# A change to a kernel

A Trainium2 kernel in raw Bass. Each change is traced through the code before it is run; then its result is given, and at the end why.

## The inputs

From the reference program:

~~~python
D_MODEL = 1024
BATCH = 1
SEQ = 1024
DEPTH = 2
N_HEADS = D_MODEL // 128
QK_NOPE_DIM = 64
QK_ROPE_DIM = 32
QK_HEAD_DIM = QK_NOPE_DIM + QK_ROPE_DIM
V_HEAD_DIM = 64
ATTN_WIDTH = N_HEADS * V_HEAD_DIM
Q_LORA_RANK = D_MODEL // 4
KV_LORA_RANK = D_MODEL // 4
ROPE_THETA = 10000.0
Q_BLOCK = 128
FOURIER_WIDTH = D_MODEL // 2
FOURIER_GROUP_DIM = 128
N_FOURIER_GROUPS = FOURIER_WIDTH // FOURIER_GROUP_DIM
N_BRANCHES = 2
NORM_EPS = 1e-6
IN_WIDTH = (Q_LORA_RANK + KV_LORA_RANK + QK_ROPE_DIM + ATTN_WIDTH
            + 2 * FOURIER_WIDTH + N_BRANCHES * D_MODEL)
DEPTH_2 = 1
D_MIX = D_MODEL
ATT_HEADS = 8
ATT_HEAD_DIM = 64
ATT_WIDTH = ATT_HEADS * ATT_HEAD_DIM
KV_LATENT = 128
IDX_HEADS = 8
IDX_DIM = 32
TOPK_MAX = 256
SSM_WIDTH = D_MIX - ATT_WIDTH
GROUP_CH = 16
N_GROUPS = SSM_WIDTH // GROUP_CH
STATE = 64
DT_MIN = 0.001
DT_MAX = 0.1
LN_EPS = 1e-5
RMS_EPS = 1e-6
DEEPNORM_ALPHA = (2 * DEPTH_2) ** 0.25
DEEPNORM_BETA = (8 * DEPTH_2) ** -0.25
def setup_inputs(seed=0):
    out = dict(first_inputs(seed))
    for name, value in second_inputs(seed + 1).items():
        if name != "x":
            out[name + "_2"] = value
    return out
def setup_inputs(seed=0):
    import zlib
    import numpy as np
    out = dict(_drawn_inputs(seed))
    spreads = {}
    factors = {'norm_g': 4.479,
     'q_latent_g': 8.0,
     'kv_latent_g': 8.0,
     'w_uq': 3.597,
     'w_ukv': 3.25,
     'q_head_g': 8.0,
     'k_head_g': 8.0,
     'w_attn_proj': 3.245,
     'b_merge': 8.0,
     'kv_norm_g_2': 8.0,
     'w_uk_2': 3.288,
     'w_uv_2': 2.678,
     'log_dt_2': 64.0,
     'a_re_2': 64.0,
     'a_im_2': 64.0,
     'b_re_2': 64.0,
     'b_im_2': 64.0,
     'c_re_2': 64.0,
     'c_im_2': 64.0,
     'b_glu_2': 64.0,
     'ln_b_2': 5.699}
    for name, (base, spread) in spreads.items():
        noise = np.random.default_rng([zlib.crc32(name.encode()), seed]).standard_normal(out[name].shape)
        drawn = base * np.exp(spread * noise) if base else spread * noise
        out[name] = __import__('jax').numpy.asarray(drawn.astype(out[name].dtype))
    for name, factor in factors.items():
        out[name] = (out[name] * factor).astype(out[name].dtype)
    return out
~~~

## The kernel

This version passes the check below. Parts that the changes do not touch are left out, as marked.

~~~python
from contextlib import ExitStack
import numpy as np
import concourse.bass as bass
from concourse import mybir
ALU = mybir.AluOpType
ACT = mybir.ActivationFunctionType
AX = mybir.AxisListType
F32 = mybir.dt.float32
F32R = mybir.dt.float32r
P = 128
S = 1024
D = 1024
NT = S // P
KD = D // P
L = 2
H = 8
QL = KVL = 256
NOPE, ROPE, VD = 64, 32, 64
QK = NOPE + ROPE
HR = ROPE // 2
AW = H * VD
FW = 512
FG = FW // P
QF = S // 4
DF = QF + 1
EPS = 1e-6
C_PE, C_ZA, C_U, C_ZF = 512, 544, 1056, 1568
C_GA, C_GF = 2080, 3104
H_ACT = 6
N_SPLIT = 8 + 2 * KD
UNITS = H * NT
N_ROWS = KD + 4 + 2 * KD
ROUND = [1 + 2 * NT, 2 * NT, 8, NT, 4 * NT, NT + 1, 8, 0, 8, 8, 8 * KD, 2 * NT]
FIXED = [UNITS // 2, 0, UNITS // 2, 0, UNITS + 1, UNITS + 1, H + 1, 4 * H - 2]
CHUNKS = [(3, "c"), (1, "u"), (2, "up"), (1, "dft"), (1, "zf"), (1, "za")]
CHUNKS += [(4, f"gate{m}") for m in range(KD)] + [(1, "out0"), (1, "out1")]
W_SLOTS = 2
C_COLS = QL + KVL + ROPE
W_DMAS = [sum(n for n, _ in CHUNKS[s::W_SLOTS]) for s in range(W_SLOTS)]
W_TAKES = [sum(n > 0 for n, _ in CHUNKS[s::W_SLOTS]) for s in range(W_SLOTS)]
KVC = 128
IH, ID = 8, 32
TOPK = 256
CH, NG, NST = 16, 32, 64
SW = CH * NG
CL = 8
NC = S // CL
NPAIR = NG // 2
HP = NPAIR // 4
ALPHA = 2 ** 0.25
LN_EPS = 1e-5
MASKED = -3.0e38
TAKEN = -3.4e38
C2_C, C2_GA, C2_U, C2_GS = 512, 936, 1448, 1960
NIDX = C2_GA - C2_C
S5_LOADS = 4 + 2
LATE = [(t, h) for t in (1, 2, 3) for h in range(H)]
LATE += [(t, h) for t in (4, 5, 6) for h in (1, 3, 5, 6, 7) for _ in range(2)]
START = [("x", 0)] + [s for t in range(NT - 1) for s in (("x", t + 1), ("c", t))] + [("c", NT - 1)]
def start_banks(i):
    return (1 + 2 * i) % 8, (2 + 2 * i) % 8
def qk_steps(h):
    return [1, 2, 3, 5] if h == 1 else [NT * (h - 1) + n for n in (-1, 1, 3, 5)]
QK_TURNS = {u: (h, i) for h in range(1, H) for i, u in enumerate(qk_steps(h))}
def turn_bank(h, i):
    return 4 + i if h == 0 else 7
Y_LAST = [6, 6, 2, 3, 4, 5, 6, 7]
def y_parts(m):
    return [(0, 8)] if m < 3 else [(0, 2), (m, 8)] if m < 7 else [(7, 8)]
def y_back(m):
    return 2 * max(0, m - 2) + 2 * (m == 7)
class Banks:
    def __init__(self, full, free):
        self.full, self.free = full, free
        self.n = [1] * 8
    def count(self, b):
        return self.n[b]
    def take(self, b):
        self.n[b] += 1
        return self.n[b] - 1
    def skip(self, n):
        for i in range(n):
            self.n[i % 8] += 1
class Steps:
    def __init__(self, eng, sem):
        self.eng, self.sem, self.n = eng, sem, 0
    def done(self, ins):
        ins.then_inc(self.sem, 1)
        self.n += 1
    def wait(self):
        self.eng.wait_ge(self.sem, self.n)
    def link(self, ins):
        self.done(ins)
        self.wait()
def build(nc, a, out):
    with ExitStack() as ctx:
        def sb(name, shape, dt=F32):
            return ctx.enter_context(nc.sbuf_tensor(name, shape, dt))
        def sb2(name, rounded, shape):
            with nc.sbuf_tensor(name, shape, F32) as plain:
                pass
            return plain, sb(rounded, shape, F32R)
        def sem(name):
            return ctx.enter_context(nc.semaphore(name))
        PS = ctx.enter_context(nc.psum_tensor("PS", [P, 8, 512], F32))
        hT, hHi = sb2("hT", "hHi", [P, KD, S])
        R0, uHi = sb2("R0", "uHi", [P, 8, 1024])
        R1, hLo = sb2("R1", "hLo", [P, 8, 1024])
        R2a, R2aR = sb2("R2a", "R2aR", [P, 4, 1024])
        R2b, R2bR = sb2("R2b", "R2bR", [P, 4, 1024])
        R3a, R3aR = sb2("R3a", "R3aR", [P, 4, 1024])
        R3b, R3bR = sb2("R3b", "R3bR", [P, 4, 1024])
        W, WR = sb2("W", "WR", [P, W_SLOTS, KD * C_COLS])
        ident = sb("ident", [P, P])
        dft_d = sb("dft_d", [P, 2 * P])
        u_mid = sb("u_mid", [P, FG, P])
        cosT = sb("cosT", [P, NT, HR])
        sinT = sb("sinT", [P, NT, HR])
        eps = sb("eps", [P, 1])
        rows = sb("rows", [P, P])
        pT = sb("pT", [P, N_ROWS])
        gq = sb("gq", [P, QK])
        gk = sb("gk", [P, QK])
        ssx = sb("ssx", [P, NT])
        rsx = sb("rsx", [P, NT])
        ssc = sb("ssc", [P, 2 * NT])
        ssh = sb("ssh", [P, 2, NT, H])
        rsh = sb("rsh", [P, 2, NT, H])
        kpe = sb("kpe", [P, NT, ROPE])
        kro = sb("kro", [P, NT, ROPE])
        rt = sb("rt", [P, 4, NT, HR])
        rtp = sb("rtp", [P, 4, NT, HR])
        negm = sb("negm", [P, UNITS])
        sums = sb("sums", [P, 2 * UNITS])
        rsum, rinv = sums[:, 0:UNITS], sums[:, UNITS:2 * UNITS]
        mark = sb("mark", [P, 1])
        epsl = sb("epsl", [P, 1])
        x1 = R1
        xn = [R2a[:, t, :] if t < 4 else R2b[:, t - 4, :] for t in range(NT)]
# ... lines 140 to 144 left out
        V = R3a[:, :, :].rearrange("p a b -> p (a b)").rearrange("p (j c) -> p j c", j=NT)
# ... lines 146 to 157 left out
        PT = [R2b[:, 2, :], R2b[:, 3, :]]
# ... lines 159 to 164 left out
        mT = R0
        yLo = [R2aR[:, k, :] for k in range(4)] + [R3bR[:, k, :] for k in range(4)]
        yHi = [R3aR[:, 2 + j, :] if j < 2 else uHi[:, j, :] for j in range(8)]
        hTmp = [R3aR[:, 2 * (k % 2), :] if k < 4 else R3aR[:, k - 4, :] for k in range(KD)]
        uwHi = [R3bR[:, 2 * i, :].rearrange("p (k c) -> p k c", k=8) for i in range(2)]
        uwLo = [R3bR[:, 2 * i + 1, :].rearrange("p (k c) -> p k c", k=8) for i in range(2)]
        mTmp = [R3aR[:, 2 + i, :] for i in range(2)]
        mHi, mLo = uHi, hHi
# ... lines 173 to 176 left out
        sg = R3a[:, :, :].rearrange("p a b -> p (a b)").rearrange("p (i c) -> p i c", c=512)
        def flat(t):
            return t[:, :, :].rearrange("p a b -> p (a b)")
        r3a, r3b, r2b, hTf = flat(R3a), flat(R3b), flat(R2b), flat(hT)
        xT = hT
        sel, at = [], 0
# ... lines 183 to 194 left out
        U = r0[:, 0:4096].rearrange("p (j c) -> p j c", j=CL)
        U4 = r0[:, 0:4096].rearrange("p (g j c) -> p g j c", g=NG, j=CL)
        Y = U
        UT = r0[:, 4096:8192].rearrange("p (g c) -> p g c", g=NG)
        yT = r0[:, 4096:8192].rearrange("p (k s) -> p k s", k=4)
        y2Hi, y2Lo = uHi[:, 0:4, :], uHi[:, 4:8, :]
        gluHi = [R3bR[:, 2 + i // 2, (i % 2) * 512:(i % 2 + 1) * 512].rearrange("p (k c) -> p k c", k=4)
                 for i in range(4)]
        def glu_weights(w, i):
            m = 4 * (i % 2) + i // 2
            return w[:, 1, 0:4096].rearrange("p (k c) -> p k c", k=4)[:, :, m * P:(m + 1) * P]
# ... lines 206 to 211 left out
        CT = flat(u_mid).rearrange("p (i q c) -> p i q c", i=2, q=NPAIR)
        Bb = rt[:, :, :, :].rearrange("p a b c -> p (a b c)").rearrange("p (i q c) -> p i q c", i=2, q=NPAIR)
        Braw = r3b[:, 1728:2240].rearrange("p (i q c) -> p i q c", i=2, q=NPAIR)
        s5c = gk[:, 0:3 * NPAIR].rearrange("p (i q) -> p i q", i=3)
        apow = kpe[:, :, :].rearrange("p a b -> p (a b)").rearrange("p (i q j) -> p i q j", i=2, q=NPAIR)
        def part(t, lo, f, n=1024):
            return t[:, lo + n * (f % 2):lo + n * (f % 2) + n]
        G = [part(r3b, 0, f).rearrange("p (i q j c) -> p i q j c", i=2, q=HP, j=CL) for f in range(2)]
        st_ = [part(r3b, 0, f).rearrange("p (i q c) -> p i q c", i=2, q=HP) for f in range(2)]
        M1 = [part(r3b, 2048, f).rearrange("p (i q c) -> p i q c", i=2, q=HP) for f in range(2)]
        X = M1
        K16 = [R1[0:CH, 6 + f, :].rearrange("p (g c) -> p g c", g=2 * HP) for f in range(2)]
        rot = [part(r3a, 0, f).rearrange("p (i q c) -> p i q c", i=2, q=HP) for f in range(2)]
        TT = [part(r3a, 2048, f).rearrange("p (g c) -> p g c", g=2 * HP) for f in range(2)]
        ca_re = [part(r2b, 3072, f, 512).rearrange("p (q i c) -> p q i c", q=HP, i=CL) for f in range(2)]
        ca_ni = [x.rearrange("p (q i c) -> p q i c", q=HP, i=CL) for x in
                 (r2a[:, 3584:4096], rtp[:, :, :, :].rearrange("p a b c -> p (a b c)"))]
        mix = R1
        DT = rinv[0:CH, 0:NG]
        dtmp = kro[0:CH, 0:2 * HP, 0:CH]
        vb = [r3b[:, 0:512], r3b[:, 512:1024]]
        gb = [r3b[:, 1024:1536], r3b[:, 1536:2048]]
        kvg = sinT[:, :, :].rearrange("p a b -> p (a b)")
        qT2 = R3a
        wuk = r2b[:, 3072:3584]
        wukT = CT.rearrange("p i q c -> p (i q c)").rearrange("p (m c) -> p m c", m=4)
        wuv = Bb.rearrange("p i q c -> p (i q c)").rearrange("p (h d) -> p h d", h=H)
        qlT = R0
        Pb2 = [r3b[:, 0:1024], r3b[:, 1024:2048]]
        xt = [r3b[:, 2048:3072], r3b[:, 3072:4096]]
        lng, lnb = r3a[:, 0:1024], r3a[:, 1024:2048]
        att = [r3a[:, 2048:2560], r3a[:, 2560:3072]]
        olT = [r3a[:, 3072:3584], r3a[:, 3584:4096]]
        PT2 = [hTf[:, i * 4096:(i + 1) * 4096].rearrange("p (k c) -> p k c", k=NT) for i in range(2)]
        tri = dft_d[:, 0:P]
        ki4 = r3b[:, 2304:2304 + KD * 4 * ID].rearrange("p (k c) -> p k c", k=KD)
        xres = nc.dram_tensor("xres", (S, D), F32, kind="Internal").ap()
        rsums = nc.dram_tensor("rsums", (H, S), F32, kind="Internal").ap()
        full = [sem(f"bank_full{b}") for b in range(8)]
        free = [sem(f"bank_free{b}") for b in range(8)]
        w_in_slot = [sem(f"w_loaded{s}") for s in range(W_SLOTS)]
        w_used = [sem(f"w_used{s}") for s in range(W_SLOTS)]
        s_const = sem("constants_loaded")
        s_xin = [sem(f"x_loaded{t}") for t in range(NT)]
        s_par = sem("parameters_loaded")
        s_xsave = sem("x_saved")
        s_xback = sem("x_reloaded")
        s_init = sem("memsets_done")
        s_std = sem("x_std_ready")
        s_xn = sem("x_normed")
        s_cn = sem("c_normed")
        s_half = sem("folded_once")
        s_fold = sem("folded_twice")
        s_odd = sem("odd_part_copied")
# ... lines 266 to 336 left out
        def unit_chunk(c):
            return 4 + c // 4 if c < 8 else 6 + (c - 8) // 2
        def loaded(eng, l, i):
            s = i % W_SLOTS
            eng.wait_ge(w_in_slot[s], 16 * (l * W_DMAS[s] + sum(n for n, _ in CHUNKS[s:i + 1:W_SLOTS])))
            return s
        def w_tile(eng, l, i, m):
            s = loaded(eng, l, i)
            return W[:, s, 0:4096].rearrange("p (k c) -> p k c", k=8)[:, :, m * P:(m + 1) * P]
        def w_row(eng, l, i, k):
            return W[:, loaded(eng, l, i), k * 512:(k + 1) * 512]
        def unit_weights(eng, l, c):
            if c < 8:
                return w_tile(eng, l, unit_chunk(c), c % 4)
            s = loaded(eng, l, unit_chunk(c))
            return W[:, s, (c % 2) * 1024:(c % 2 + 1) * 1024].rearrange("p (k c) -> p k c", k=8)
        def y_weights(w, l, m, lo, hi):
            return w[:, (6 + m) % W_SLOTS, 2048 + lo * P:2048 + hi * P]
        def y_weights_hi(l, m, lo, hi):
            return WR[:, (6 + m) % W_SLOTS, 3072 + lo * P:3072 + hi * P]
        marks = {}
        block = ctx.enter_context(nc.Block())
        @block.tensor
        def _(pe):
            bk = Banks(full, free)
            pe.wait_ge(s_const, 64)
            pe.wait_ge(s_init, 3)
            def begin(b):
                pe.wait_ge(free[b], bk.take(b))
                return PS[:, b, :]
            def weights(l, i):
                s = i % W_SLOTS
                pe.wait_ge(w_in_slot[s], 16 * (l * W_DMAS[s] + sum(n for n, _ in CHUNKS[s:i + 1:W_SLOTS])))
                return W[:, s, :]
            def k_of(slot):
                return slot[:, 0:4096].rearrange("p (k c) -> p k c", k=8)
            for l in range(L):
                pe.wait_ge(s_par, 96 * l + 96)
                b0 = begin(0)
                pe.transpose(b0[:, 0:P], rows[:, :], ident[:, :]).then_inc(full[0], 1)
                hT_free = []
                for i, (what, t) in enumerate(START):
                    b = start_banks(i)
                    if what == "x":
                        pe.wait_ge(s_xn, l * NT + t + 1)
                        for j in range(2):
                            o = begin(b[j])
                            for k in range(4):
                                f = 4 * j + k
                                mm = pe.transpose(o[:, k * P:(k + 1) * P], xn[t][:, f * P:(f + 1) * P], ident[:, :])
                            mm.then_inc(full[b[j]], 1)
                        hT_free.append((b[1], bk.count(b[1])))
# ... lines 389 to 415 left out
                for t in range(NT):
                    pe.wait_ge(s_cn, l * NT + t + 1)
                    o = begin(t % 8)
                    for k in range(4):
                        mm = pe.transpose(o[:, k * P:(k + 1) * P], c_tok[:, t, k * P:(k + 1) * P], ident[:, :])
                        if t == k == 0:
                            mm.then_inc(w_used[1], 1)
# ... lines 423 to 473 left out
                def qk_turn(h, i):
                    pe.wait_ge(s_stage, l * 2 * H + 2 * h + i // 2 + 1)
                    b = turn_bank(h, i)
                    o = begin(b)
                    for j in range(4):
                        t = 4 * (i % 2) + j
                        mm = pe.transpose(o[:, j * P:(j + 1) * P], stage[:, i // 2, t, :], ident[:, :])
                        if h == i == j == 0:
                            mm.then_inc(w_used[1], 1)
                    mm.then_inc(full[b], 1)
# ... lines 484 to 499 left out
                def p_turn(u):
                    pe.wait_ge(free[2 * (u % 2)], bk.count(2 * (u % 2)))
                    for j in range(2):
                        o = begin(4 + j)
                        for k in range(4):
                            c = 4 * j + k
                            mm = pe.transpose(o[:, k * P:(k + 1) * P], Pb[u % 2][:, c * P:(c + 1) * P], ident[:, :])
                        mm.then_inc(full[4 + j], 1)
                    pt_count.append((bk.count(4), bk.count(5)))
# ... lines 509 to 534 left out
                def follows(c):
                    return 0 < c <= 8 or c % 2 == 1
# ... lines 537 to 560 left out
                o = begin(7)
                pe.transpose(o[:, 0:P], sums[:, :], ident[:, :]).then_inc(full[7], 1)
                for c in range(1, 8):
                    for n in range(2):
# ... lines 565 to 620 left out
            def weights2(i):
                sl = i % W_SLOTS
                pe.wait_ge(w_in_slot[sl], 16 * (L * W_DMAS[sl] + i // W_SLOTS + (3 if sl == 0 else 1)))
                return W[:, sl, :]
            pe.wait_ge(s_xnew, L + 1)
            for t in range(NT):
                for j in range(2):
                    b = (2 * t + j) % 8
                    o = begin(b)
                    for k in range(4):
                        f = 4 * j + k
                        mm = pe.transpose(o[:, k * P:(k + 1) * P], x1[:, t, f * P:(f + 1) * P], ident[:, :])
                    mm.then_inc(full[b], 1)
            x_done = [bk.count(b) for b in range(8)]
# ... lines 635 to 637 left out
            for i in range(3):
                pe.transpose(o[:, i * NPAIR:(i + 1) * NPAIR], prow[0:NPAIR, i, :], ident[0:NPAIR, 0:NPAIR])
            pe.transpose(o[0:CH, 64:64 + NG], drow, ident[0:NG, 0:NG])
            pe.transpose(o[:, P:P + KD], rows[0:KD, :], ident[0:KD, 0:KD]).then_inc(full[0], 1)
            wi = weights2(0)[:, 0:KD * NIDX].rearrange("p (k c) -> p k c", k=KD)
            for b in range(8):
# ... lines 644 to 664 left out
            for i in range(2):
                b = (7 + i) % 8
                o = begin(b)
                for k in range(4):
                    mm = pe.transpose(o[:, k * P:(k + 1) * P], craw[:, 4 * i + k, :], ident[:, :])
                mm.then_inc(full[b], 1)
            marks["C"] = (bk.count(7), bk.count(0))
            def gates(i, last, tiles=range(4)):
                wz = k_of(weights2(i))
                for m in tiles:
                    for n in range(2):
                        b = 2 * m + n
                        o = begin(b)
                        for k in range(KD):
                            mm = pe.matmul(o, wz[:, k, m * P:(m + 1) * P], xT[:, k, n * 512:(n + 1) * 512],
                                           start=(k == 0), stop=(k == 7))
                            if m == n == k == 0 and last is not None:
                                mm.then_inc(w_used[last], 1)
                        mm.then_inc(full[b], 1)
            m1_free = {}
            def s5_kernel(f):
# ... lines 686 to 688 left out
                for i in range(2):
                    o = begin(i)
                    for q in range(HP):
                        mm = pe.transpose(o[:, q * P:(q + 1) * P], G[p][:, i, q, :, :], ident[:, :])
                    mm.then_inc(full[i], 1)
                m1_free[f] = bk.count(1)
# ... lines 695 to 708 left out
            def s5_states(f):
                p = f % 2
                pe.wait_ge(free[1], m1_free[f])
                for i in range(2):
                    o = begin(4 + i)
                    for q in range(HP):
                        for hh in range(2):
                            mm = pe.matmul(o[hh * NST:(hh + 1) * NST, q * NC:(q + 1) * NC],
                                           M1[p][:, i, q, hh * NST:(hh + 1) * NST], UT[:, 2 * (f * HP + q) + hh, :],
                                           start=True, stop=True)
                    mm.then_inc(full[4 + i], 1)
                marks["states", f] = bk.count(5)
# ... lines 721 to 757 left out
            for j in range(2):
                o = begin(j)
                for k in range(4):
                    t = 4 * j + k
                    pe.wait_ge(s2_c, t + 1)
                    mm = pe.transpose(o[:, k * P:(k + 1) * P], c2[:, t, :], ident[:, :])
                mm.then_inc(full[j], 1)
            wu = k_of(weights2(1))
# ... lines 766 to 772 left out
            for b in range(8):
                o = begin(b)
                for k in range(4):
                    g = 4 * b + k
                    mm = pe.transpose(o[:, k * P:(k + 1) * P], r0[:, g * P:(g + 1) * P], ident[:, :])
                    if b == k == 0:
                        mm.then_inc(w_used[1], 1)
# ... lines 780 to 797 left out
            for i in range(CL):
                o = begin(i)
                for k in range(4):
                    mm = pe.transpose(o[:, k * P:(k + 1) * P], Y[:, i, k * P:(k + 1) * P], ident[:, :])
                    if i == k == 0:
                        mm.then_inc(w_used[1], 1)
# ... lines 804 to 825 left out
            for m in range(4):
                mm = pe.transpose(o[:, m * P:(m + 1) * P], wuk[:, m * P:(m + 1) * P], ident[:, :])
                if m == 0:
                    mm.then_inc(w_used[1], 1)
# ... lines 830 to 838 left out
                    pe.matmul(o, wukT[r_, h // 2, :], qT2[r_, h // 2, n * 512:(n + 1) * 512],
                              start=True, stop=True).then_inc(full[b], 1)
            marks["qlat"] = bk.count(0)
            marks["attention"] = list(bk.n)
            def scores2(u):
                t, h = u // H, u % H
                b = 2 * (u % 2)
                if t in (0, 4):
                    pe.wait_ge(free[ql_free[h, t // 4][0]], ql_free[h, t // 4][1])
                if t == 4 and h < 2:
                    pe.wait_ge(free[b + 1], bk.count(b + 1))
                begin(b)
                w = (t + 1) * P
                for n in range((w + 511) // 512):
                    mm = pe.matmul(PS[:, b + n, 0:min(512, w - 512 * n)], qlT[:, h, t * P:(t + 1) * P],
                                   c2T[:, n * 512:min(w, n * 512 + 512)], start=True, stop=True)
                mm.then_inc(full[b], 1)
            def p_turn2(u):
                t = u // H
                pe.wait_ge(free[2 * (u % 2)], bk.count(2 * (u % 2)))
                for j in range(2):
                    if 4 * j > t:
                        continue
                    o = begin(4 + j)
                    for c in range(4 * j, min(4 * j + 4, t + 1)):
                        mm = pe.transpose(o[:, (c % 4) * P:(c % 4 + 1) * P], Pb2[u % 2][:, c * P:(c + 1) * P], ident[:, :])
                    mm.then_inc(full[4 + j], 1)
                pt2[u] = (bk.count(4), bk.count(5))
            def latent_out(t, hg):
                u = H * t + 4 * hg + 3
                pe.wait_ge(free[4], pt2[u][0])
                pe.wait_ge(free[5], pt2[u][1])
                o = begin(6)
                for k in range(t + 1):
                    mm = pe.matmul(o, c2[:, k, :], PT2[hg][:, k, :], start=(k == 0), stop=(k == t))
                mm.then_inc(full[6], 1)
                ol_free[hg] = bk.count(6)
            def att_out(t):
                o = begin(7)
                if t == 0:
                    pe.wait_ge(s2_wv, 16)
                pe.wait_ge(free[6], ol_free[1])
                for h in range(H):
                    mm = pe.matmul(o[:, h * VD:(h + 1) * VD], olT[h // 4][:, (h % 4) * P:(h % 4 + 1) * P], wuv[:, h, :],
                                   start=True, stop=True)
                mm.then_inc(full[7], 1)
            def att_turn(t):
                pe.wait_ge(free[7], bk.count(7))
                o = begin(6)
                for k in range(4):
                    mm = pe.transpose(o[:, k * P:(k + 1) * P], att[t % 2][:, k * P:(k + 1) * P], ident[:, :])
                mm.then_inc(full[6], 1)
                turn_free[0] = bk.count(6)
            def out_half(t, n, half):
                if (n, half) == (1, 0):
                    pe.wait_ge(free[6], turn_free[0])
                    if t == 0:
                        pe.wait_ge(s2_glu, 8)
                wo = k_of(weights2(6 + n)) if t == half == 0 else k_of(W[:, n, :])
                o = begin(6 + n) if half == 0 else PS[:, 6 + n, :]
                for k in range(4 * half, 4 * half + 4):
                    mm = pe.matmul(o, mix[:, k, t * P:(t + 1) * P], wo[:, k, :], start=(k == 0), stop=(k == 7))
                if half == 1:
                    mm.then_inc(full[6 + n], 1)
            pt2, ol_free, turn_free = {}, {}, {}
            scores2(0)
            for u in range(H * NT):
                t, h = u // H, u % H
                if u + 1 < H * NT:
                    scores2(u + 1)
                if h == 5:
                    latent_out(t, 0)
                if t >= 1:
                    if h == 1:
                        latent_out(t - 1, 1)
                    if h == 2:
                        att_out(t - 1)
                    if h == 3:
                        att_turn(t - 1)
                    if h >= 4:
                        out_half(t - 1, 1 - (h - 4) // 2, h % 2)
                p_turn2(u)
            latent_out(NT - 1, 1)
            att_out(NT - 1)
            att_turn(NT - 1)
            for i in range(4):
                out_half(NT - 1, 1 - i // 2, i % 2)
        @block.sync
        def _(sp):
            sp.dma_start(ident[:, :], a["c_ident"]).then_inc(s_const, 16)
            sp.dma_start(dft_d[:, :], a["c_dft_d"]).then_inc(s_const, 16)
            sp.dma_start(cosT[:, :, :], a["c_cos"].rearrange("(t p) c -> p t c", p=P)).then_inc(s_const, 16)
            sp.dma_start(sinT[:, :, :], a["c_sin"].rearrange("(t p) c -> p t c", p=P)).then_inc(s_const, 16)
            def parameters(l):
                for dst, name, n in [(0, "norm_g", KD), (KD, "q_latent_g", 2), (KD + 2, "kv_latent_g", 2)]:
                    sp.dma_start(rows[dst:dst + n, :], a[name][l].rearrange("(k p) -> k p", p=P)).then_inc(s_par, 16)
                sp.dma_start(rows[KD + 4:N_ROWS, :],
                             a["b_merge"][l].rearrange("b (k p) -> (b k) p", p=P)).then_inc(s_par, 16)
                sp.dma_start(gq[:, :], a["q_head_g"][l].partition_broadcast(P)).then_inc(s_par, 16)
                sp.dma_start(gk[:, :], a["k_head_g"][l].partition_broadcast(P)).then_inc(s_par, 16)
            def chunk(l, i):
                n, name = CHUNKS[i]
                if n == 0:
                    return
                s = i % W_SLOTS
                takes = 1 + l * W_TAKES[s] + sum(c[0] > 0 for c in CHUNKS[s:i:W_SLOTS])
                sp.wait_ge(w_used[s], takes)
                slot = W[:, s, 0:4096]
                k512 = slot.rearrange("p (k c) -> p k c", k=8)
                def load(dst, src):
                    sp.dma_start(dst, src).then_inc(w_in_slot[s], 16)
                def win(c0, w=512):
                    return a["w_in"][l, :, c0:c0 + w].rearrange("(k p) c -> p k c", p=P)
                if name == "c":
                    c = W[:, s, :].rearrange("p (k c) -> p k c", k=8)
# ... lines 954 to 1006 left out
            def small(dst, src, q):
                sp.dma_start(dst, src).then_inc(q, 16)
            def load2(i, srcs):
                sl = i % W_SLOTS
                sp.wait_ge(w_used[sl], 1 + L * W_TAKES[sl] + i // W_SLOTS)
                for dst, src in srcs(W[:, sl, 0:4096]):
                    sp.dma_start(dst, src).then_inc(w_in_slot[sl], 16)
            def cols(c0, w):
                return lambda slot: [(slot[:, 0:KD * w].rearrange("p (k c) -> p k c", k=KD),
                                      a["w_in_2"][0, :, c0:c0 + w].rearrange("(k p) c -> p k c", p=P))]
# ... lines 1017 to 1023 left out
            def idx_cols(slot):
                dst = slot[:, 0:KD * NIDX].rearrange("p (k c) -> p k c", k=KD)
                parts, at_ = [], 0
                for c0, w in ((0, KVC), (KVC + IH * ID + ID, IH), (KVC, IH * ID + ID)):
                    parts.append((dst[:, :, at_:at_ + w], a["w_in_2"][0, :, C2_C + c0:C2_C + c0 + w]
                                  .rearrange("(k p) c -> p k c", p=P)))
                    at_ += w
                return parts
# ... lines 1032 to 1056 left out
            for n in range(2):
                load2(6 + n, lambda slot, n=n: [(slot.rearrange("p (k c) -> p k c", k=KD),
                      a["w_out_2"][0, :, n * 512:(n + 1) * 512].rearrange("(k p) c -> p k c", p=P))])
            sp.wait_ge(full[0], marks["qlat"])
            small(lng, a["ln_g_2"][0].partition_broadcast(P), s2_ln)
            small(lnb, a["ln_b_2"][0].partition_broadcast(P), s2_ln)
            sp.wait_ge(s_xsave, 16 * (L + 1))
            for t in range(NT):
                if t >= 2:
                    sp.wait_ge(s2_od[t % 2], 16 * (t // 2))
                small(xt[t % 2], xres[t * P:(t + 1) * P, :], s2_xt[t % 2])
                if t >= 1:
                    sp.wait_ge(s2_o, t)
                    small(out[0, (t - 1) * P:t * P, :], xt[(t - 1) % 2], s2_od[(t - 1) % 2])
            sp.wait_ge(s2_o, NT)
            small(out[0, (NT - 1) * P:, :], xt[(NT - 1) % 2], s2_od[(NT - 1) % 2])
            for i in range(2):
                sp.wait_ge(s2_od[i], 16 * (NT // 2))
        @block.scalar
        def _(act):
            bk = Banks(full, free)
            st = Steps(act, s_act)
            for t in range(NT):
                act.dma_start(x1[:, t, :], a["x"][0, t * P:(t + 1) * P, :]).then_inc(s_xin[t], 16)
            act.wait_ge(s_init, 3)
            def arrive(b):
                act.wait_ge(full[b], bk.take(b) + 1)
                return PS[:, b, :]
            for l in range(L):
                def x_std(t):
                    act.wait_ge(s_xin[t], 16)
                    act.wait_ge(free[t], x_done[t])
                    st.link(act.activation(xn[t], x1[:, t, :], ACT.Square, accum_out=ssx[:, t:t + 1]))
                    act.activation(ssx[:, t:t + 1], ssx[:, t:t + 1], ACT.Sqrt, bias=eps[:, :], scale=1.0 / D
                                   ).then_inc(s_std, 1)
                def rounded_for_u(k):
                    act.activation(uHi[:, k, :], hT[:, k, :], ACT.Copy).then_inc(s_uhi, 1)
                def u_weights(m):
                    if m >= 2:
                        act.wait_ge(s_uwdone, l * 3 + m - 1)
                    act.activation(uwHi[m % 2], w_tile(act, l, 1, m), ACT.Copy).then_inc(s_uwhi, 1)
                x_done = [bk.count(t) for t in range(NT)]
                for t in range(3):
                    x_std(t)
                bk.take(0)
                for i, (what, t) in enumerate(START):
                    b = start_banks(i)
                    if what == "x":
                        for j in range(2):
                            bk.take(b[j])
                        if t == NT - 1:
# ... lines 1108 to 1163 left out
                def qk_copy(h, i):
                    o = arrive(turn_bank(h, i))
                    dst = qkT[h % 2][i // 2]
                    act.activation(dst[:, (i % 2) * 512:(i % 2 + 1) * 512], o, ACT.Copy
                                   ).then_inc(s_qkT, 1)
                def round_h(k):
                    act.activation(hTmp[k], hT[:, k, :], ACT.Copy).then_inc(s_hhi, 1)
                def in_place(k):
                    act.wait_ge(s_hlo, l * KD + k + 1)
                    act.activation(hHi[:, k, :], hT[:, k, :], ACT.Copy).then_inc(s_hin[0], 1)
                def round_weights(c):
                    w = unit_weights(act, l, c)
                    if c >= 2:
                        act.wait_ge(s_wdone, l * N_SPLIT + c - 1)
                    act.activation(wHi[c % 2], w, ACT.Copy).then_inc(s_whi, 1)
# ... lines 1179 to 1261 left out
            def flat_bank(b, lo, hi):
                return PS[:, b:b + 2, :].rearrange("p a c -> p (a c)")[:, lo:hi]
# ... lines 1264 to 1300 left out
            def silu_gates(k0, banks=range(8)):
                for b in banks:
                    o = arrive(b)
                    act.activation(mix[:, k0 + b // 2, (b % 2) * 512:(b % 2 + 1) * 512], o, ACT.Silu
                                   ).then_inc(free[b], 1)
            def s5_kernel(f):
                p = f % 2
                for i in range(2):
                    o = arrive(i)
                    act.activation(M1[p][:, i], o.rearrange("p (q c) -> p q c", q=HP), ACT.Copy).then_inc(free[i], 1)
                for i in range(2):
                    o = arrive(2 + i)
                    act.activation(K16[p][:, i:2 * HP:2, :], o[0:CH, :].rearrange("p (g c) -> p g c", g=HP), ACT.Copy
                                   ).then_inc(free[2 + i], 1)
            def s5_states(f):
                p = f % 2
                act.wait_ge(s2_R, f // 2 + 1)
                for i in range(2):
                    o = arrive(4 + i)
                    act.activation(st_[p][:, i], o.rearrange("p (q c) -> p q c", q=HP), ACT.Copy
                                   ).then_inc(free[4 + i], 1)
            def s5_outputs(f):
                for i in range(2):
                    o = arrive(6 + i)
                    g0 = 2 * HP * f
                    y = Y[:, :, g0 * CH:(g0 + 2 * HP) * CH].rearrange("p i (q h c) -> p h q i c", q=HP, h=2)
                    act.activation(y[:, i], o.rearrange("p (q i c) -> p q i c", q=HP, i=CL), ACT.Gelu_apprx_tanh
                                   ).then_inc(free[6 + i], 1)
# ... lines 1329 to 1361 left out
            def glu_round(i):
                act.activation(gluHi[i % 4], glu_weights(W, i), ACT.Copy).then_inc(s2_gwhi, 1)
# ... lines 1364 to 1395 left out
            def latent_copy(hg):
                o = arrive(6)
                act.activation(olT[hg], o, ACT.Copy).then_inc(free[6], 1)
            def ln_std(t):
                act.wait_ge(s2_r, t + 1)
                st.link(act.activation(r2b[:, 3072:4096], xt[t % 2], ACT.Square, accum_out=rsx[:, t:t + 1]))
                act.activation(rsx[:, t:t + 1], rsx[:, t:t + 1], ACT.Sqrt, bias=epsl[:, :], scale=1.0 / D
                               ).then_inc(s2_sq, 1)
            for u in range(H * NT):
# ... lines 1405 to 1417 left out
                w = (t + 1) * P
                act.activation(Pb2[u % 2][:, 0:w], Pb2[u % 2][:, 0:w], ACT.Exp, scale=-1.0,
                               bias=negm[:, u:u + 1], accum_out=rsum[:, u:u + 1]).then_inc(free[b], 1)
                if h == 5:
# ... lines 1422 to 1426 left out
                if t >= 1 and h == 3:
                    bk.take(6)
                if t >= 1 and h == 5:
                    bk.take(7)
                if t >= 1 and h == 7:
                    bk.take(6)
                if t >= 2 and h == 2:
                    ln_std(t - 2)
            bk.take(4)
            o = arrive(5)
            act.activation(PT2[1][:, 4:8, 3 * P:4 * P], o.rearrange("p (k c) -> p k c", k=4), ACT.Copy
                           ).then_inc(free[5], 1)
            latent_copy(1)
            ln_std(NT - 2)
            ln_std(NT - 1)
        @block.vector
        def _(dve):
            bk = Banks(full, free)
            st = Steps(dve, s_dve)
            for q in (*full, *free, *w_used, s_xnew):
                dve.sem_inc(q, 1)
            dve.memset(eps[:, :], EPS).then_inc(s_init, 1)
            dve.memset(rows[:, :], 0.0).then_inc(s_init, 1)
            dve.memset(u_mid[:, :, :], 0.0).then_inc(s_init, 1)
            dve.wait_ge(s_init, 3)
            dve.wait_ge(s_const, 64)
            def arrive(b):
                dve.wait_ge(full[b], bk.take(b) + 1)
                return PS[:, b, :]
            for l in range(L):
                o = arrive(0)
                dve.tensor_copy(pT[:, :], o[:, 0:N_ROWS]).then_inc(free[0], 1)
                dve.wait_ge(free[0], bk.count(0))
                dve.wait_ge(s_par, 96 * l + 96)
                st.done(dve.tensor_scalar(gq[:, :], gq[:, :], float(QK) ** -0.5, None, ALU.mult))
                def norm(t):
                    dve.wait_ge(s_std, l * NT + t + 1)
                    st.link(dve.reciprocal(rsx[:, t:t + 1], ssx[:, t:t + 1]))
                    dve.tensor_scalar(xn[t], x1[:, t, :], rsx[:, t:t + 1], None, ALU.mult).then_inc(s_xn, 1)
                def u_rest(k):
                    dve.wait_ge(s_uhi, l * KD + k + 1)
                    dve.tensor_tensor(hLo[:, k, :], hT[:, k, :], uHi[:, k, :].bitcast(F32), ALU.subtract
                                      ).then_inc(s_ulo, 1)
                def u_weights_rest(m):
                    w = w_tile(dve, l, 1, m)
                    dve.wait_ge(s_uwhi, l * 4 + m + 1)
                    dve.tensor_tensor(uwLo[m % 2], w, uwHi[m % 2].bitcast(F32), ALU.subtract).then_inc(s_uwlo, 1)
                norm(0)
                for i, (what, t) in enumerate(START):
                    b = start_banks(i)
                    if what == "x":
# ... lines 1478 to 1562 left out
                def head_out(h):
                    dve.wait_ge(free[2], sums_ready[h])
                    st.done(dve.reciprocal(rinv[:, NT * h:NT * h + NT], rsum[:, NT * h:NT * h + NT]))
                    o = arrive(6)
                    dst = oT[VD * (h % 2):VD * (h % 2) + VD, h // 2, :].rearrange("p (a e c) -> p e a c", e=2, c=P)
                    dve.tensor_copy(dst[:, 0], o[0:VD, :].rearrange("p (a c) -> p a c", c=P))
                    dve.tensor_copy(dst[:, 1], o[VD:P, :].rearrange("p (a c) -> p a c", c=P)).then_inc(free[6], 1)
                def qk_rest(h, i):
                    b = turn_bank(h, i)
                    o = arrive(b)
                    at_ = slice((i % 2) * 512, (i % 2 + 1) * 512)
                    dve.wait_ge(s_qkT, l * 4 * H + 4 * h + i + 1)
                    dve.tensor_tensor(qkT_lo[h % 2][i // 2][:, at_], o,
                                      qkT[h % 2][i // 2][:, at_].bitcast(F32), ALU.subtract).then_inc(free[b], 1)
                def rest_of_h(k):
                    dve.wait_ge(s_hhi, l * KD + k + 1)
                    dve.tensor_tensor(hLo[:, k, :], hT[:, k, :], hTmp[k].bitcast(F32), ALU.subtract
                                      ).then_inc(s_hlo, 1)
# ... lines 1581 to 1607 left out
                def rest(c):
                    w = unit_weights(dve, l, c)
                    dve.wait_ge(s_whi, l * N_SPLIT + c + 1)
                    dve.tensor_tensor(wLo[c % 2], w, wHi[c % 2].bitcast(F32), ALU.subtract).then_inc(s_wlo, 1)
# ... lines 1612 to 1633 left out
                def m_rest(k):
                    dve.wait_ge(s_mhi, l * KD + k + 1)
                    dve.tensor_tensor(mLo[:, k, :], mT[:, k, :], mTmp[k % 2].bitcast(F32), ALU.subtract
                                      ).then_inc(s_mlo, 1)
                def w_out_rest(i):
                    w = w_row(dve, l, 14 + i // KD, i % KD)
                    dve.wait_ge(s_ohi, l * 2 * KD + i + 1)
                    dve.tensor_tensor(woLo[i % 4], w, woHi[i % 4].bitcast(F32), ALU.subtract).then_inc(s_olo, 1)
                def whole(j, n):
                    ns = slice(n * 512, (n + 1) * 512)
                    x = (oT if j < 4 else fT)[:, j % 4, ns]
                    st.done(dve.tensor_tensor(x, yLo[j][:, ns].bitcast(F32), yHi[j][:, ns].bitcast(F32), ALU.add))
# ... lines 1646 to 1723 left out
            def v(name):
                if name not in names:
                    names[name] = scr[:, next(slot), :]
                return names[name]
            def ts(out_, in_, a1, a2, op0, op1=None):
                st.link(dve.tensor_scalar(out_, in_, a1, a2, op0, op1) if op1 is not None else
                        dve.tensor_scalar(out_, in_, a1, None, op0))
            def stt(out_, in0, c, in1, op0, op1):
                st.link(dve.scalar_tensor_tensor(out=out_, in0=in0, scalar=c, in1=in1, op0=op0, op1=op1))
            def tt(out_, in0, in1, op):
                st.link(dve.tensor_tensor(out_, in0, in1, op))
            ROUNDER = 1.5 * 2.0 ** 23
# ... lines 1736 to 1839 left out
            def wide(x):
                return x.unsqueeze(2).broadcast_to([P, NPAIR, CH])
# ... lines 1842 to 1879 left out
            def select(t, part=range(TOPK // 8)):
                for _ in part:
                    st.link(dve.max(m8, sel[t]))
                    st.link(dve.match_replace(sel[t], m8, sel[t], TAKEN))
                if TOPK // 8 - 1 not in part:
                    return
                ts(sel[t], sel[t], TAKEN, MASKED, ALU.is_gt, ALU.mult)
# ... lines 1887 to 1914 left out
            def att_norm(t):
                dve.wait_ge(free[2], sums2[t])
                st.link(dve.reciprocal(rinv[:, H * t:H * t + H], rsum[:, H * t:H * t + H]))
                o = arrive(7)
                dve.tensor_tensor(att[t % 2].rearrange("p (h d) -> p h d", h=H), o.rearrange("p (h d) -> p h d", h=H),
                                  rinv[:, H * t:H * t + H].unsqueeze(2).broadcast_to([P, H, VD]), ALU.mult
                                  ).then_inc(free[7], 1)
            def att_gate(t):
                o = arrive(6)
                m = mix[:, 0:4, t * P:(t + 1) * P]
                dve.tensor_tensor(m, m, o.rearrange("p (k c) -> p k c", k=4), ALU.mult).then_inc(free[6], 1)
# ... lines 1926 to 1942 left out
            def layer_norm(t):
                x = xt[t % 2]
                dve.wait_ge(s2_ln, 32)
                dve.wait_ge(s2_sq, t + 1)
                st.link(dve.reciprocal(rsx[:, t:t + 1], rsx[:, t:t + 1]))
                stt(x, x, rsx[:, t:t + 1], lng, ALU.mult, ALU.mult)
                dve.tensor_tensor(x, x, lnb, ALU.add).then_inc(s2_o, 1)
            def turned(u):
                t, h = u // H, u % H
                n = min(4, t + 1)
                o = arrive(4)
                if t >= 4:
                    bk.take(5)
                dve.tensor_copy(PT2[h // 4][:, 0:n, (h % 4) * P:(h % 4 + 1) * P],
                                o[:, 0:n * P].rearrange("p (k c) -> p k c", k=n)).then_inc(free[4], 1)
            sums2 = {}
            for u in range(H * NT):
# ... lines 1960 to 1965 left out
                if u >= 2:
                    bp = 2 * (u % 2)
                    dve.wait_ge(full[4 + (((u - 2) // H) >= 4)], bk.count(4 + (((u - 2) // H) >= 4)))
                dve.tensor_tensor_reduce(Pb2[u % 2][:, 0:w], PS[:, b:b + 2, :].rearrange("p a c -> p (a c)")[:, 0:w],
                                         sel[t], -1.0, 3.4e38, ALU.add, ALU.min, negm[:, u:u + 1]).then_inc(s2_nm, 1)
                if u >= 1:
# ... lines 1972 to 1985 left out
                    if h == 4:
                        layer_norm(t - 2)
                if t >= 1:
                    if h == 1:
                        bk.take(6)
                    if h == 2:
                        att_norm(t - 1)
                    if h == 3:
                        att_gate(t - 1)
                    if h == 6:
                        residual(t - 1, 1)
            turned(H * NT - 1)
            residual(NT - 2, 0)
            bk.take(6)
            att_norm(NT - 1)
            att_gate(NT - 1)
            layer_norm(NT - 2)
            residual(NT - 1, 1)
            residual(NT - 1, 0)
            layer_norm(NT - 1)
        @block.gpsimd
        def _(pool):
            bk = Banks(full, free)
            st = Steps(pool, s_pool)
            q3 = q_tok.rearrange("p t (h c) -> p t h c", h=H)
            pool.wait_ge(s_const, 64)
            for l in range(L):
                for n in ROUND[:7]:
                    bk.skip(n)
                h2 = S // 2
                pool.wait_ge(s_half, l + 1)
                pool.tensor_tensor(fold[:, :, 0, :], once[:, :, 0:QF], once[:, :, h2:QF:-1], ALU.add)
                pool.tensor_tensor(fold[:, :, 1, :], once[:, :, 0:QF], once[:, :, h2:QF:-1], ALU.subtract)
                for e, op in ((2, ALU.subtract), (3, ALU.add)):
                    pool.tensor_tensor(fold[:, :, e, 1:QF], once[:, :, h2 + 1:h2 + QF], once[:, :, S - 1:h2 + QF:-1], op)
                pool.memset(fold[:, :, 2, 0:1], 0.0)
                pool.tensor_copy(fold[:, :, 3, 0:1], once[:, :, h2 + QF:h2 + QF + 1])
                pool.tensor_copy(u_mid[:, :, 0:1], once[:, :, QF:QF + 1]).then_inc(s_fold, 1)
                pool.wait_ge(s_hrs, l + 1)
                qs, ks = stage[:, 0, :, 0:QK], stage[:, 1, :, 0:QK]
                pool.memset(stage[:, :, :, QK:P], 0.0)
                x1p, x2p = qs[:, :, NOPE:NOPE + HR], qs[:, :, NOPE + HR:QK]
                def over(gain, n):
                    return gain.unsqueeze(1).broadcast_to([P, NT, n])
                for h in range(H):
                    rq = rsh[:, 0, :, h:h + 1]
                    rk = rsh[:, 1, :, h:h + 1]
                    if h == 1:
                        pool.wait_ge(full[4], bk.count(4))
                        pool.wait_ge(full[5], bk.count(5))
                    elif h >= 2:
# ... lines 2037 to 2070 left out
            def mul(o, x, y):
                st.done(pool.tensor_tensor(o, x, y, ALU.mult))
            def add(o, x, y, op=ALU.add):
                return pool.tensor_tensor(o, x, y, op)
# ... lines 2075 to 2110 left out
            def skip(f):
                p = f % 2
                if f >= 1:
                    pool.wait_ge(s2_K, f)
                pool.wait_ge(free[3], marks["kernel", f])
                gs = slice(2 * HP * f, 2 * HP * (f + 1))
                st.link(pool.tensor_tensor(dtmp, ident[0:CH, 0:CH].unsqueeze(1).broadcast_to([CH, 2 * HP, CH]),
                                           DT[:, gs].unsqueeze(2).broadcast_to([CH, 2 * HP, CH]), ALU.mult))
                add(K16[p][:, :, 0:CH], K16[p][:, :, 0:CH], dtmp).then_inc(s2_K, 1)
            def rotations(f):
                R, T = (x[:, 0:2048].rearrange("p (f i q c) -> p f i q c", f=2, i=2, q=HP) for x in (r3a, r3b))
                R0_, R1_, W0, W1 = R[:, :, 0], R[:, :, 1], T[:, :, 0], T[:, :, 1]
                def first(i):
                    return s5c[:, i, f * HP:(f + 2) * HP].rearrange("p (f q) -> p f q", f=2).unsqueeze(3)
# ... lines 2125 to 2155 left out
            def rotate(f):
                p = f % 2
                R = rot[p]
# ... lines 2159 to 2208 left out
            def glu_rest(i):
                pool.wait_ge(s2_gwhi, i + 1)
                pool.tensor_tensor(glu_weights(WR, i), glu_weights(W, i), gluHi[i % 4].bitcast(F32), ALU.subtract
                                   ).then_inc(s2_gwlo, 1)
# ... lines 2213 to 2225 left out
def tables():
# ... lines 2227 to 2231 left out
    def angle(freq):
        return 2 * np.pi * (i * freq % S).astype(np.float64) / S
# ... lines 2234 to 2238 left out
    return {
        "c_ident": np.eye(P, dtype=f),
        "c_cos": np.cos(ang.astype(np.float64)).astype(f), "c_sin": np.sin(ang.astype(np.float64)).astype(f),
        "c_tri": np.where(np.arange(P)[None] <= np.arange(P)[:, None], 0, MASKED).astype(f),
# ... lines 2243 to 2245 left out
def kernel(**inputs):
# ... lines 2247 to 2250 left out
    for name, v in {**inputs, **tables()}.items():
        v = np.ascontiguousarray(v)
        arrays[f"in_{name}"] = v
        a[name] = nc.dram_tensor(f"in_{name}", v.shape, mybir.dt.from_np(v.dtype), kind="ExternalInput").ap()
    out = nc.dram_tensor("out_0", (1, S, D), F32, kind="ExternalOutput").ap()
# ... lines 2256 to 2259 left out
~~~

## The check

Each version is built for the chip and then run in the instruction-level simulator with its race detector on. The run must end, and the outputs must be finite and agree with the reference within bounds. A version can fail by a data race, a semaphore race, a deadlock, NaN or inf, wrong values, a read of memory that it has not written, or a refusal by the build. The simulator fills memory that was never written with NaN and refuses most reads of bytes that still belong to an earlier tile. The race detector takes semaphore waits and drains, with what follows from them, as order. Queue order serves between TensorE's matmuls and transposes, except in the row-tile case below; on another engine it does not order a compute instruction's write after an earlier compute instruction's read, whatever the distance. It also counts as data races, when nothing orders them, two engines on one PSUM bank and 32-partition quadrant, reads included; two matmuls from different row tiles of one tiling mode into one bank and quadrant; and two Pool instructions in which different Q7 cores both read or both write the same 16 partitions, the cores being counted from each operand's start partition. A wait on an engine's compute instruction covers its earlier compute instructions. Most reads of SBUF or PSUM bytes last written under another tensor's name are refused, padding included.

## Change 1, to the kernel above

~~~diff
--- before.py
+++ after.py
@@ -111,7 +111,8 @@
         R3a, R3aR = sb2("R3a", "R3aR", [P, 4, 1024])
         R3b, R3bR = sb2("R3b", "R3bR", [P, 4, 1024])
         W, WR = sb2("W", "WR", [P, W_SLOTS, KD * C_COLS])
-        ident = sb("ident", [P, P])
+        identP, identR = sb2("ident", "identR", [P, P])
+        ident = identR[:, :].bitcast(F32)
         dft_d = sb("dft_d", [P, 2 * P])
         u_mid = sb("u_mid", [P, FG, P])
         cosT = sb("cosT", [P, NT, HR])
@@ -237,6 +238,8 @@
         wukT = CT.rearrange("p i q c -> p (i q c)").rearrange("p (m c) -> p m c", m=4)
         wuv = Bb.rearrange("p i q c -> p (i q c)").rearrange("p (h d) -> p h d", h=H)
         qlT = R0
+        r3bR = flat(R3bR)
+        Pb2R = [r3bR[:, 0:1024], r3bR[:, 1024:2048]]
         Pb2 = [r3b[:, 0:1024], r3b[:, 1024:2048]]
         xt = [r3b[:, 2048:3072], r3b[:, 3072:4096]]
         lng, lnb = r3a[:, 0:1024], r3a[:, 1024:2048]
@@ -359,7 +362,7 @@
         @block.tensor
         def _(pe):
             bk = Banks(full, free)
-            pe.wait_ge(s_const, 64)
+            pe.wait_ge(s_const, 65)
             pe.wait_ge(s_init, 3)
             def begin(b):
                 pe.wait_ge(free[b], bk.take(b))
@@ -861,7 +864,7 @@
                         continue
                     o = begin(4 + j)
                     for c in range(4 * j, min(4 * j + 4, t + 1)):
-                        mm = pe.transpose(o[:, (c % 4) * P:(c % 4 + 1) * P], Pb2[u % 2][:, c * P:(c + 1) * P], ident[:, :])
+                        mm = pe.transpose(o[:, (c % 4) * P:(c % 4 + 1) * P].bitcast(F32R), Pb2R[u % 2][:, c * P:(c + 1) * P], identR[:, :])
                     mm.then_inc(full[4 + j], 1)
                 pt2[u] = (bk.count(4), bk.count(5))
             def latent_out(t, hg):
@@ -925,7 +928,7 @@
                 out_half(NT - 1, 1 - i // 2, i % 2)
         @block.sync
         def _(sp):
-            sp.dma_start(ident[:, :], a["c_ident"]).then_inc(s_const, 16)
+            sp.dma_start(identP[:, :], a["c_ident"]).then_inc(s_const, 16)
             sp.dma_start(dft_d[:, :], a["c_dft_d"]).then_inc(s_const, 16)
             sp.dma_start(cosT[:, :, :], a["c_cos"].rearrange("(t p) c -> p t c", p=P)).then_inc(s_const, 16)
             sp.dma_start(sinT[:, :, :], a["c_sin"].rearrange("(t p) c -> p t c", p=P)).then_inc(s_const, 16)
@@ -1079,6 +1082,8 @@
             for t in range(NT):
                 act.dma_start(x1[:, t, :], a["x"][0, t * P:(t + 1) * P, :]).then_inc(s_xin[t], 16)
             act.wait_ge(s_init, 3)
+            act.wait_ge(s_const, 64)
+            act.activation(identR[:, :], identP[:, :], ACT.Copy).then_inc(s_const, 1)
             def arrive(b):
                 act.wait_ge(full[b], bk.take(b) + 1)
                 return PS[:, b, :]
@@ -1449,7 +1454,7 @@
             dve.memset(rows[:, :], 0.0).then_inc(s_init, 1)
             dve.memset(u_mid[:, :, :], 0.0).then_inc(s_init, 1)
             dve.wait_ge(s_init, 3)
-            dve.wait_ge(s_const, 64)
+            dve.wait_ge(s_const, 65)
             def arrive(b):
                 dve.wait_ge(full[b], bk.take(b) + 1)
                 return PS[:, b, :]
@@ -2008,7 +2013,7 @@
             bk = Banks(full, free)
             st = Steps(pool, s_pool)
             q3 = q_tok.rearrange("p t (h c) -> p t h c", h=H)
-            pool.wait_ge(s_const, 64)
+            pool.wait_ge(s_const, 65)
             for l in range(L):
                 for n in ROUND[:7]:
                     bk.skip(n)
~~~

### Trace

1. The diff, hunk by hunk.
 - `ident` becomes two names over one [P, P] area from `sb2`: `identP` (F32) and `identR` (F32R). `ident` is now `identR[:, :].bitcast(F32)`.
 - `r3bR = flat(R3bR)` and `Pb2R`, two views of 1024 columns at 0 and 1024, are added beside `Pb2`, which stays on `r3b`.
 - The tensor queue waits for `s_const` 65 instead of 64.
 - The transposes in `p_turn2` read `Pb2R` and `identR`, and write banks 4 and 5 through `.bitcast(F32R)`.
 - The sync DMA of `c_ident` writes `identP`.
 - The scalar queue waits for `s_const` 64, copies `identP` into `identR` and adds 1 to `s_const`.
 - The vector and Pool queues wait for 65.

2. Space and address of the identity. `sb2` opens the plain tensor, closes it, and enters the rounded one with the same shape. Both hold 128 * 4 = 512 bytes per partition, and only the rounded one stays allocated. The old `ident` also took 512 bytes, so there is no growth, and later tensors keep their offsets.

3. Does the identity have a writer under the name that is read? The DMA writes `identP`. The scalar copy reads `identP` and writes `identR` over the same bytes. Every later use of `ident` is a bitcast of `identR`, so its name agrees with the last writer. `ident` being a view rather than a tensor does no harm to `ident[:, :]`, `ident[0:NG, 0:NG]` or Pool's `ident[0:CH, 0:CH].unsqueeze(1)`, which are plain slices. Zeros and ones survive rounding exactly. The copy reads and writes each element at one address, in one instruction.

4. Can the start deadlock? The four constant DMAs add 16 each, giving 64. The scalar queue first waits for `s_init` 3, then for `s_const` 64. The vector queue issues its three memsets, each incrementing `s_init`, before its own `s_const` wait. Thus `s_init` reaches 3, the scalar copy runs, and `s_const` reaches 65. Tensor, vector and Pool then pass. There is no cycle.

5. Could 65 be met by different increments? The scalar increment follows a wait for all 64, and the printed increments of `s_const` are those four DMAs and this copy. The value 65 therefore implies both the DMAs and the copy. Scalar's wait at 64 cannot be met by its own increment, which comes later. The Trainium skill's DMA page says a DMA's data has landed only at the full count, and 64 is the full count for four transfers. The copy's increment is attached to the engine instruction itself, so it marks completion. This closes for the printed lines; hidden lines are not guessed at.

6. Are the new transpose operands legal? Input `Pb2R[...]` is F32R [128, 128], the identity is F32R [128, 128], and the output view is F32R of 128 columns, 512 bytes. The Trainium skill's PSUM page says a transpose writes the input dtype uncast, so matching output and input types is the right form. Four of them fill columns 0 to 511, one 2 KiB bank. The element is still 4 bytes, so the pairing rule for 1- and 2-byte transposes does not apply. The readers take `PS` as F32, and PSUM has only the one name `PS`, so the output bitcast changes no tensor name.

7. Who writes the data that `Pb2R` reads? `Pb2 = [r3b[:, 0:1024], r3b[:, 1024:2048]]`, with `r3b = flat(R3b)`. The vector queue writes it: `dve.tensor_tensor_reduce(Pb2[u % 2][:, 0:w], ...)`. The scalar queue then rewrites it in place: `act.activation(Pb2[u % 2][:, 0:w], Pb2[u % 2][:, 0:w], ACT.Exp, ...)`. No hunk alters either line. Both writes go out under the name `R3b`, dtype F32.

8. First trip by hand, u = 0, t = 0, h = 0. Here w = 128. The vector instruction writes `R3b` columns 0 to 127, and the exponential writes the same 128 columns under `R3b`, then increments `free[0]`. In `p_turn2(0)`, the tensor queue waits for `free[0]`, takes bank 4, skips j = 1 since 4 > 0, and transposes `Pb2R[0][:, 0:128]`. That is `R3bR` bytes 0 to 511, the very bytes just written as `R3b`. Order is present, through `free[0]`, but the name is not the writer's.

9. Does an instruction between them write those bytes as `R3bR`? The exponential's increment releases the transpose, and `Pb2R` appears in the diff only in its definition and in `p_turn2`. No conversion is added. Earlier `R3bR` writers of those bytes, such as `uwHi` and `yLo`, belong to the layers before, and on those bytes the `Pb2` writes of this trip come last. The check refuses a read of bytes last written under another tensor's name, and these are such bytes.

10. Middle and last trips. At u = 33, t = 4, h = 1: w = 640, `R3b` columns 1024 to 1663 are written, and five transposes read those columns as `R3bR`, four into bank 4 and one into bank 5. At u = 63, t = 7: w = 1024, and eight transposes read columns 1024 to 2047. Each has the same mismatch, so no trip escapes.

11. Is the mismatch harmless because other places cross names as well? The printed uses keep to the writer's name: `yLo[j][:, ns].bitcast(F32)` reads the rounded tensor, `uHi[:, k, :].bitcast(F32)` likewise, and in-place rounding reads `hT` before writing `hHi`. `glu_rest` reads `W` and writes `WR`. The identity in this diff follows the same discipline by an explicit copy. `Pb2R` alone lacks a writer under its name.

12. Could the build or the numbers fail first? A rounding check at build would concern producers of F32R operands. Seen by tensor name, the printed producers of `R3bR` write F32R outputs, so such a check need not object; seen by bytes, it could. The Trainium skill does not say. Wrong values would need the read to be carried out first, and any rounding of probabilities would be small.

13. Weighing. The identity setup, semaphore counts, space and PSUM shapes close. What remains is the first transpose of `p_turn2(0)`, reading `R3bR` bytes last written as `R3b`. It is certain on every schedule and is expected to be refused in the simulator as a read of another tensor's data. A refusal by the build over unrounded F32R input is the lesser possibility.

Verdict before the run: it reads memory that it has not written, or goes out of bounds (chance of passing: 8 in 100).

### Result

The version passed the check.

## Why change 1 passed

A near version read memory that it had not written, or went out of bounds:

~~~text
RuntimeError: Attempt to read data for sbuf tensor ident (id: 22) accessed memory that's potentially conflicting with
  - identR (line 98, 
~~~

From that version to this one:

~~~diff
--- before.py
+++ after.py
@@ -112,5 +112,6 @@
         R3b, R3bR = sb2("R3b", "R3bR", [P, 4, 1024])
         W, WR = sb2("W", "WR", [P, W_SLOTS, KD * C_COLS])
-        ident, identR = sb2("ident", "identR", [P, P])
+        identP, identR = sb2("ident", "identR", [P, P])
+        ident = identR[:, :].bitcast(F32)
         dft_d = sb("dft_d", [P, 2 * P])
         u_mid = sb("u_mid", [P, FG, P])
@@ -928,5 +929,5 @@
         @block.sync
         def _(sp):
-            sp.dma_start(ident[:, :], a["c_ident"]).then_inc(s_const, 16)
+            sp.dma_start(identP[:, :], a["c_ident"]).then_inc(s_const, 16)
             sp.dma_start(dft_d[:, :], a["c_dft_d"]).then_inc(s_const, 16)
             sp.dma_start(cosT[:, :, :], a["c_cos"].rearrange("(t p) c -> p t c", p=P)).then_inc(s_const, 16)
@@ -1083,5 +1084,5 @@
             act.wait_ge(s_init, 3)
             act.wait_ge(s_const, 64)
-            act.activation(identR[:, :], ident[:, :], ACT.Copy).then_inc(s_const, 1)
+            act.activation(identR[:, :], identP[:, :], ACT.Copy).then_inc(s_const, 1)
             def arrive(b):
                 act.wait_ge(full[b], bk.take(b) + 1)
@@ -1454,5 +1455,5 @@
             dve.memset(u_mid[:, :, :], 0.0).then_inc(s_init, 1)
             dve.wait_ge(s_init, 3)
-            dve.wait_ge(s_const, 64)
+            dve.wait_ge(s_const, 65)
             def arrive(b):
                 dve.wait_ge(full[b], bk.take(b) + 1)
@@ -2013,5 +2014,5 @@
             st = Steps(pool, s_pool)
             q3 = q_tok.rearrange("p t (h c) -> p t h c", h=H)
-            pool.wait_ge(s_const, 64)
+            pool.wait_ge(s_const, 65)
             for l in range(L):
                 for n in ROUND[:7]:
~~~

The identity is where this could most easily have broken. The DMA writes `identP`, then `act.activation(identR[:, :], identP[:, :], ACT.Copy).then_inc(s_const, 1)` rewrites the same 512 bytes per partition under `identR`. The line `ident = identR[:, :].bitcast(F32)` makes every later F32 use a view of that last writer. Tensor, vector and Pool wait for 65, that is 4 * 16 + 1, so what follows those waits comes after the copy; the vector queue's three memsets come before its wait, and the copy itself waits for them through `s_init`.

In the near version `ident` was the plain tensor of the pair. The message names a read of `ident` in conflict with `identR`. The reader is not named; likely it is a transpose or another later use of the plain name. That version's vector and Pool waits stood at 64; a race through them is not run.

`Pb2R` reads bytes whose last printed writer is the exponential on `Pb2`, under `R3b`. The waits order it: the exponential increments `free[b]`, and `p_turn2` waits for it. The run accepted this read. The check's wording about names refuses most such reads, not all, and neither a printed line nor the message explains the difference from `ident`. The pass is thus a fact of the run, its mechanism unsettled. The Trainium skill's PSUM page gives transposes the input dtype uncast, which fits the F32R output view. Outputs stayed within bounds in the simulator; exactness of an F32R transpose on the chip is not run.

The trace in hindsight. Step 9 went wrong: "The check refuses a read of bytes last written under another tensor's name, and these are such bytes." Its facts hold: `act.activation(Pb2[u % 2][:, 0:w], ...)` writes as `R3b`, and `p_turn2` reads `Pb2R`. What was assumed is that the name rule applies to this read. The run shows it did not stop there. Step 13 then called this read certain on every schedule, which holds, and expected its refusal with only 8 chances in 100 of passing, which a rule known only from one sentence could not carry.

The printed code shows the order through `free[b]`, equal addresses from `sb2`, and 4-byte elements on both sides, so the bytes read are the ones meant. It does not show the checker's exception, so only less certainty could be drawn from it. Steps 3 to 5 close the real identity risk correctly. Step 10's numbers recount: u = 33 gives w = 640 and five transposes, u = 63 gives eight. The second possibility in step 12, a build refusal, did not occur.

To carry over. When a shared constant gains a rounded copy over its own bytes, check that every later reader uses the last writer's name and waits for the copy. Treat the acceptance of a plain-name write read through the rounded alias as a fact of these transposes' data operand alone: it shows nothing for another reader.
